# A change to a kernel

A Trainium2 kernel in raw Bass. Each change is traced through the code before it is run; then its result is given, and at the end why.

## The inputs

From the reference program:

~~~python
D_MODEL = 1024
BATCH = 1
SEQ = 256
DEPTH = 2
GRID_W = 64
CTX_LEN = 256
HEAD_DIM = 64
N_HEADS_A = 8
N_KV_A = 2
N_HEADS_B = 8
N_KV_B = 2
N_HEADS_N = 8
BRANCH_WIDTH = 8 * HEAD_DIM
N_BRANCHES = 3
Q_BLOCK = 128
WINDOW = 128
NA_ROWS = 8
NA_COLS = 16
ROPE_THETA = 10000.0
N_EXPERTS = 16
N_GROUPS = 4
EXPERTS_PER_GROUP = N_EXPERTS // N_GROUPS
TOP_K = 2
D_FF_EXPERT = 512
EPS = 1e-6
NEG_INF = -1e30
ATTN_SCALE = HEAD_DIM ** -0.5
IN_SPLITS = (N_HEADS_A * HEAD_DIM, N_KV_A * HEAD_DIM, N_KV_A * HEAD_DIM,
             N_HEADS_B * HEAD_DIM, N_KV_B * HEAD_DIM, N_KV_B * HEAD_DIM,
             N_HEADS_N * HEAD_DIM, N_HEADS_N * HEAD_DIM, N_HEADS_N * HEAD_DIM,
             N_BRANCHES * D_MODEL)
IN_COLS = sum(IN_SPLITS)
IN_OFFSETS = tuple(int(o) for o in np.cumsum(IN_SPLITS)[:-1])
kernel_name = 'hybrid_dit_parallel_attn_moe'
_drawn_inputs = setup_inputs
def setup_inputs(seed: int = 0) -> dict:
    key = jax.random.key(seed)
    ks = jax.random.split(key, 24)
    def nrm(k, shape, s):
        return jax.random.normal(k, shape, jnp.float32) * s
    return {
        'x': nrm(ks[0], (BATCH, SEQ, D_MODEL), 1.0),
        'c': nrm(ks[1], (BATCH, D_MODEL), 1.0),
        'ctx': nrm(ks[2], (BATCH, CTX_LEN, D_MODEL), 1.0),
        'c_ctx': nrm(ks[3], (D_MODEL,), 1.0),
        'w_mod': nrm(ks[4], (DEPTH, D_MODEL, 6 * D_MODEL), 0.5 * D_MODEL ** -0.5),
        'b_mod': nrm(ks[5], (DEPTH, 6 * D_MODEL), 0.02),
        'norm1': 1.0 + nrm(ks[6], (DEPTH, D_MODEL), 0.1),
        'norm2': 1.0 + nrm(ks[7], (DEPTH, D_MODEL), 0.1),
        'w_in': nrm(ks[8], (DEPTH, D_MODEL, IN_COLS), D_MODEL ** -0.5),
        'q_norm_a': 1.0 + nrm(ks[9], (DEPTH, HEAD_DIM), 0.1),
        'k_norm_a': 1.0 + nrm(ks[10], (DEPTH, HEAD_DIM), 0.1),
        'sink_b': nrm(ks[11], (DEPTH, N_HEADS_B), 1.0),
        'rpb_n': nrm(ks[12], (DEPTH, N_HEADS_N, 2 * NA_ROWS - 1, 2 * NA_COLS - 1), 0.5),
        'w_branch': nrm(ks[13], (DEPTH, N_BRANCHES, BRANCH_WIDTH, D_MODEL), BRANCH_WIDTH ** -0.5),
        'w_out': nrm(ks[14], (DEPTH, D_MODEL, D_MODEL), D_MODEL ** -0.5),
        'w_router': nrm(ks[15], (D_MODEL, N_EXPERTS), D_MODEL ** -0.5),
        'router_bias': nrm(ks[16], (N_EXPERTS,), 0.01),
        'w_e_gate': nrm(ks[17], (DEPTH, N_EXPERTS, D_MODEL, D_FF_EXPERT), D_MODEL ** -0.5),
        'w_e_up': nrm(ks[18], (DEPTH, N_EXPERTS, D_MODEL, D_FF_EXPERT), D_MODEL ** -0.5),
        'w_e_down': nrm(ks[19], (DEPTH, N_EXPERTS, D_FF_EXPERT, D_MODEL), D_FF_EXPERT ** -0.5),
        'final_norm': 1.0 + nrm(ks[20], (D_MODEL,), 0.1),
    }
def setup_inputs(seed=0):
    import zlib
    import numpy as np
    out = dict(_drawn_inputs(seed))
    spreads = {}
    factors = {'q_norm_a': 5.666, 'k_norm_a': 3.109, 'sink_b': 8.0}
    for name, (base, spread) in spreads.items():
        noise = np.random.default_rng([zlib.crc32(name.encode()), seed]).standard_normal(out[name].shape)
        drawn = base * np.exp(spread * noise) if base else spread * noise
        out[name] = jnp.asarray(drawn.astype(out[name].dtype))
    for name, factor in factors.items():
        out[name] = (out[name] * factor).astype(out[name].dtype)
    return out
~~~

## The kernel

This version passes the check below. Parts that the changes do not touch are left out, as marked.

~~~python
from contextlib import ExitStack
import concourse.bass as bass
from concourse import mybir
F32 = mybir.dt.float32
F16 = mybir.dt.float16
BF16 = mybir.dt.bfloat16
I32 = mybir.dt.int32
ALU = mybir.AluOpType
ACT = mybir.ActivationFunctionType
AX = mybir.AxisListType.X
P = 128
D = 1024
KD = D // P
L = 2
SEQ, CTX = 256, 256
NT = (SEQ + CTX) // P
NLAT = SEQ // P
DH = 64
H = 8
NB = 3
BW = H * DH
GRID_W = 64
CW = 512
NE = 16
NBIAS = 4
NPROB = 6
HALF = P // 2
# ... lines 28 to 30 left out
CAP = P
PASS = NE * CAP
# ... lines 33 to 38 stand in the diff
NEG = -1e30
A, B, N = range(NB)
# ... lines 41 to 51 left out
M_BAND = 0
M_COLWIN = M_BAND + NLAT * CW
M_COLS = M_COLWIN + SEQ
# ... lines 55 to 61 left out
    nq = len(queries(l))
# ... lines 63 to 74 left out
def half_mods(l):
    if l == 0:
        return [(0, j, s) for j in range(FIRST, NMOD) for s in range(2)] + [(1, j, s) for j in range(FIRST) for s in range(2)]
    return [(1, j, 0) for j in range(FIRST, NMOD)]
def late_mods(l):
    steps = {}
    for i, (lm, j, _) in enumerate(half_mods(l)):
# ... lines 82 to 88 stand in the diff
    if q < 2:
        return True
    return q % 2 == 0 if l == 0 else q < 2 + HEAVY[l]
def first_row(l, q):
    return sum(CAP if full_rows(l, i) else HALF for i in range(q))
def fulls(n):
    return sum(full_rows(*divmod(i, NE)) for i in range(n))
def y_stores(l, q):
    return sum(1 if full_rows(*divmod(i, NE)) else 2 for i in range(NE * l + q + 1) if i % 2 == q % 2)
def stored_before(l, q):
    return y_stores(l, q) - (1 if full_rows(l, q) else 2)
# ... lines 100 to 106 stand in the diff
    i, nq = 0, len(queries(l))
    for n in range(NB):
        uses.append(((f"wb{n}", l), 1000 + i + 2 * nq - 1))
        for half in range(2):
# ... lines 111 to 116 left out
def plan_units():
    sections, landed, held, place = [], {}, {}, []
    total, last, done = [0] * SLOTS, [None] * SLOTS, [-SLOTS] * SLOTS
    for l in range(L):
        order, late = [], set()
        for key, end in unit_uses(l):
            slot = min(range(SLOTS), key=lambda s: (done[s], s))
# ... lines 124 to 137 left out
def build(nc, t_in, out):
    x, c, ctx_in, c_ctx = t_in["x"], t_in["c"], t_in["ctx"], t_in["c_ctx"]
    sections, landed, held, place = plan_units()
# ... lines 141 to 144 left out
    with ExitStack() as es:
        def sb(name, shape, dt=F32):
            return es.enter_context(nc.sbuf_tensor(name + "_sb", shape, dt))
        def sem(name):
            return es.enter_context(nc.semaphore(name))
        ring = sb("ring", [P, SLOTS, KD, CW])
        X = sb("X", [P, NT, D])
        HT = sb("HT", [P, KD, NT * P])
        QR = sb("QR", [P, NB * 4 * NT * P])
        KR = sb("KR", [P, 6 * D])
        MB = sb("MB", [P, 4 * D])
# ... lines 156 to 162 stand in the diff
        rbias = sb("rbias", [P, NE])
        ssq = sb("ssq", [P, NT])
        rms = sb("rms", [P, NT])
        rstd = sb("rstd", [P, NT])
# ... lines 167 to 169 left out
        cT = sb("cT", [P, KD, 2])
# ... lines 171 to 180 left out
        slot_i = sb("slot_i", [P, 2, NT], I32)
        order = sb("order", [P, NE], I32)
        sp_idx = sb("sp_idx", [P, 1], I32)
# ... lines 184 to 189 stand in the diff
        WR = [ring[:, s] for s in range(SLOTS)]
        wdown = [ring[:, s].rearrange("p a b -> p (a b)").rearrange("p (k n) -> p k n", k=4) for s in range(SLOTS)]
        qT = [QR[:, b * 4 * NT * P:(b + 1) * 4 * NT * P].rearrange("p (j n) -> p j n", j=4) for b in range(NB)]
# ... lines 193 to 198 left out
        modb = MB[:, :].rearrange("p (s a n) -> p s a n", s=2, a=2)
# ... lines 200 to 214 left out
        bias = [WK[:, SEQ * i:SEQ * i + SEQ] for i in range(NBIAS)]
        probs = [MB[:, 520 * i:520 * i + CW + 1] for i in range(NPROB)]
        hn = [WK[:, D * i:D * i + D] for i in range(2)]
        PT = [WK[:, 1024 + 512 * i:1536 + 512 * i].rearrange("p (k q) -> p k q", k=4) for i in range(2)]
        sg = [WK[:, 512 * i:512 * i + 512] for i in range(2)]
        junk = [[MB[:, D * t:D * t + D] for t in range(NT)],
# ... lines 221 to 243 stand in the diff
        hg = [QR[:, D * i:D * i + D] for i in range(2)]
        hgT = [HT[:, 2 * i:2 * i + 2].rearrange("p a (b n) -> p (a b) n", b=4) for i in range(2)]
        esg = QR[:, 4096:4608]
# ... lines 247 to 252 left out
        w_in_slot = [sem(f"w_in_slot{s}") for s in range(SLOTS)]
        tab_in = sem("tab_in")
        const_in = sem("const_in")
# ... lines 256 to 268 stand in the diff
        mod_store = [sem(f"mod_store{i}") for i in range(4)]
        modb_in = sem("modb_in")
# ... lines 271 to 274 left out
        hn_ready = sem("hn_ready")
        h_tr = sem("h_tr")
        h_copied = sem("h_copied")
# ... lines 278 to 288 left out
        bias_ready = sem("bias_ready")
# ... lines 290 to 297 left out
        branch_mm = sem("branch_mm")
# ... lines 299 to 313 left out
        flag_ready = sem("flag_ready")
        hg_in = [sem(f"hg_in{i}") for i in range(2)]
        hg_tr = sem("hg_tr")
# ... lines 317 to 330 left out
        sp = [{n: sem(f"sp{l}_{n}") for n in (
            "onehot", "idx_mm", "idx", "pad", "rows_in", "w_in", "hg_tr", "hgT", "up_mm", "silu", "a", "a_tr", "aT",
            "down_mm", "y", "stored", "step")} for l in range(L)]
        def releases(key):
# ... lines 335 to 341 stand in the diff
            if key[0] == "expert":
                _, l, s = key
                done = (eg_mm, eu_mm, ed_mm)[s % 3]
# ... lines 345 to 351 left out
            if name.startswith("g"):
                n, half = int(name[1]), int(name[2])
# ... lines 354 to 361 left out
        def _(eng):
# ... lines 363 to 418 left out
            for l in range(L):
# ... lines 420 to 441 left out
                eng.wait_ge(flag_ready, l + 1)
                most = eng.value_load(flag[0:1, 0:1], min_val=0, max_val=NT * P)
                with eng.If(most > CAP):
# ... lines 445 to 447 left out
                    with eng.Fori(0, NT - 1) as r:
                        with eng.Fori(0, NE) as e:
                            n = r * NE + e
                            eng.wait_ge(q["onehot"], n + 1)
                            for j in range(3):
                                dst = wdown[2] if j == 2 else WR[j]
                                eng.dma_start(dst, expert_source(l, e, j)).then_inc(q["w_in"], 16)
                    eng.wait_ge(q["w_in"], 48 * NE * (NT - 1))
                    eng.wait_ge(q["stored"], 16 * NE * (NT - 1))
        @block.gpsimd
        def _(eng):
            dma = eng.dma_start
# ... lines 460 to 481 stand in the diff
            dma(wr[:, :, :], t_in["w_router"].rearrange("(k p) e -> p k e", p=P)).then_inc(const_in, 16)
            def load_gout(l, part):
# ... lines 484 to 486 left out
            for l in range(L):
                nq = len(queries(l))
                M0, M = before(att_pairs, l), len(att_pairs(l))
                for i, name in enumerate(("q_norm_a", "k_norm_a")):
                    dma(gq[:, i], t_in[name][l].unsqueeze(0).broadcast_to([P, DH])).then_inc(gq_in, 16)
                if l == 0:
                    eng.wait_ge(const_in, 80)
                eng.wait_ge(nat_copied, NAT[l])
                some = t_in["x"][:, 0:HALF].broadcast_to([first_row(l, NE) // HALF, HALF, D])
                dma(hs_d[l][0:first_row(l, NE)].rearrange("(c p) d -> c p d", p=HALF), some).then_inc(rows_set, 16)
# ... lines 497 to 524 stand in the diff
                    dma(h2_d[l][P * t:P * t + P], h2n[t]).then_inc(h2_store[t % 2], 16)
                eng.wait_ge(x_att, before(out_jobs, l) + 2 * nq)
# ... lines 527 to 536 left out
                def load_rows(q):
                    n = NE * l + q
                    rows = CAP if full_rows(l, q) else HALF
# ... lines 540 to 549 stand in the diff
                        load_rows(q + 3)
                    n = NE * l + q
                    eng.wait_ge(yd_lo, n + 1)
                    eng.wait_ge(yd_hi, fulls(n + 1))
                    if full_rows(l, q):
                        dma(y_d[l][first_row(l, q):first_row(l, q) + CAP], yd[q % 2]).then_inc(y_out[q % 2], 16)
                    else:
                        for half in range(2):
                            rows = slice(first_row(l, q), first_row(l, q) + HALF)
                            dma(y_d[l][rows, CW * half:CW * half + CW],
                                yd[q % 2][HALF * half:HALF * half + HALF, 0:CW]).then_inc(y_out[q % 2], 16)
# ... lines 561 to 570 left out
                with eng.If(most > CAP):
                    q = sp[l]
                    with eng.Fori(0, NT - 1) as r:
                        with eng.Fori(0, NE) as e:
# ... lines 575 to 583 left out
                            dma(y_d[l][bass.ds(row, CAP)], yd[0]).then_inc(q["stored"], 16)
                            eng.wait_ge(q["stored"], 16 * (n + 1))
# ... lines 586 to 588 left out
            dma(modb[:, 0, 0], t_in["final_norm"].unsqueeze(0).broadcast_to([P, D])).then_inc(const_in, 16)
            for t in range(NLAT):
                eng.wait_ge(hn_ready, NT * 3 + NLAT + t + 1)
                dma(out[0, P * t:P * t + P], hn[t % 2]).then_inc(out_store, 16)
            eng.wait_ge(out_store, 16 * NLAT)
        @block.scalar
        def _(eng):
# ... lines 596 to 598 left out
            eng.dma_start(tab[:, :], t_in["tab"]).then_inc(tab_in, 16)
            for t in range(NLAT):
                eng.dma_start(X[:, t], x[0, P * t:P * t + P]).then_inc(x_in, 16)
# ... lines 602 to 609 stand in the diff
                act(squares[t], X[:, t], ACT.Square, accum_out=ssq[:, t:t + 1]).then_inc(sq_done, 1)
                n_norm += 1
                eng.wait_ge(sq_done, n_norm)
                act(rms[:, t:t + 1], ssq[:, t:t + 1], ACT.Sqrt, bias=tab[:, T_EPS:T_EPS + 1], scale=1.0 / D)\
                    .then_inc(rms_done, 1)
            def copy_h(n, t):
                eng.wait_ge(h_tr, n + 1)
# ... lines 617 to 622 stand in the diff
            for l in range(L):
# ... lines 624 to 649 stand in the diff
                    nonlocal n_nat
                    eng.wait_ge(nat_tr, n_nat + 1)
                    src = bank[4 + n_nat % 2][:, :].rearrange("p (j q) -> p j q", j=4)
                    cols = slice(P * t, P * t + P)
                    if u == "kvab":
                        dst = KR[:, 0:1024].rearrange("p (j n) -> p j n", j=2)[:, :, cols]
                        act(dst, src[:, 0:2], ACT.Copy).then_inc(nat_copied, 1)
                    else:
                        dst = kT[N] if u == "kn" else qT["abn".index(u[1])]
                        act(dst[:, :, cols], src, ACT.Copy).then_inc(nat_copied, 1)
# ... lines 660 to 782 left out
                with eng.If(most > CAP):
# ... lines 784 to 786 left out
                    with eng.Fori(0, (NT - 1) * NE) as n:
                        eng.wait_ge(q["hg_tr"], n + 1)
                        for g in range(2):
                            src = bank[6 + g][:, :].rearrange("p (k q) -> p k q", k=4)
                            act(hgT[0][:, 4 * g:4 * g + 4], src, ACT.Copy).then_inc(q["hgT"], 1)
# ... lines 792 to 797 left out
        def _(eng):
            tt, ts, stt = eng.tensor_tensor, eng.tensor_scalar, eng.scalar_tensor_tensor
            steps = [0]
            def link(ins):
# ... lines 802 to 823 stand in the diff
                slot, count = landed["mod", lm, j]
                eng.wait_ge(w_in_slot[slot], count)
                if n >= 4:
                    eng.wait_ge(acc_used, n // 2 - 1)
# ... lines 828 to 831 left out
                stt(a, WR[slot][:, KD - 1], cT[:, KD - 1, strm:strm + 1], a, ALU.mult, ALU.add).then_inc(acc_ready, 1)
            def late_rows(l, m):
                lm, j, first, end = late_mods(l)[m]
# ... lines 835 to 855 stand in the diff
                nonlocal n_norm
                n_norm += 1
                eng.wait_ge(rms_done, n_norm)
                link(eng.reciprocal(rstd[:, t:t + 1], rms[:, t:t + 1]))
            def modulated(t, dst):
                nonlocal n_hn
                s = 0 if t < NLAT else 1
                inverse_root(t)
                if n_hn >= 2:
                    eng.wait_ge(h_tr, n_hn - 1)
# ... lines 866 to 878 stand in the diff
                def heads(v, k):
                    return v.rearrange("p (h d) -> p h d", h=k)
                def normed(pb, k, gain, scale_in_root):
# ... lines 882 to 884 left out
                    if scale_in_root:
                        ts(hss[:, 0:k], hss[:, 0:k], DH * EPS, None, ALU.add).then_inc(hms_done, 1)
                    else:
                        ts(hss[:, 0:k], hss[:, 0:k], 1.0 / DH, EPS, ALU.mult, ALU.add).then_inc(hms_done, 1)
# ... lines 889 to 1026 left out
                eng.wait_ge(merged, before(merge_jobs, l) + len(merge_jobs(l)))
                eng.wait_ge(gout_in, 32 * (2 * l + 1))
                for i, (t, half) in enumerate(out_jobs(l)):
# ... lines 1030 to 1032 left out
                    eng.wait_ge(out_mm, n + 1)
                    made = bank[i % 3][:, :]
                    link(tt(made, made, gout[:, s, cols], ALU.mult))
# ... lines 1036 to 1042 stand in the diff
                    return v.unsqueeze(2).broadcast_to([P, nq, k])
                R = [P, nq, NE]
                sc, sel, key, o1, o2, pos = (v[:, 0:nq] for v in (r_sc, r_sel, r_key, r_o1, r_o2, r_pos))
# ... lines 1046 to 1176 left out
                with eng.If(most > CAP):
# ... lines 1178 to 1180 left out
                    with eng.Fori(0, NT - 1) as r:
                        ts(posm[:, 0:nq], posm[:, 0:nq], -float(CAP), None, ALU.add).then_inc(q["step"], 1)
                        with eng.Fori(0, NE) as e:
# ... lines 1184 to 1198 left out
                            eng.wait_ge(q["stored"], 16 * n + 16)
                eng.wait_ge(gout_in, 32 * (2 * l + 2))
                def add_experts(t):
# ... lines 1202 to 1205 left out
                    link(tt(y0, y0, gout[:, 0 if t < NLAT else 1], ALU.mult))
                    tt(X[:, t], X[:, t], y0, ALU.add).then_inc(x_moe, 1)
                    eng.wait_ge(x_moe, NT * l + t + 1)
# ... lines 1209 to 1219 stand in the diff
            eng.wait_ge(const_in, 96)
            for t in range(NLAT):
                inverse_root(t)
                stt(hn[t], X[:, t], rstd[:, t:t + 1], modb[:, 0, 0], ALU.mult, ALU.mult).then_inc(hn_ready, 1)
        @block.tensor
        def _(eng):
            mm = eng.matmul
            def arrived(key):
                slot, n = landed[key]
                eng.wait_ge(w_in_slot[slot], n)
                return slot
            eng.wait_ge(cT_ready, 1)
            n_h = 0
            def transposes(src, dst, count):
                for k in range(count):
# ... lines 1235 to 1241 stand in the diff
                    eng.wait_ge(h_copied, 2 * (n_h - 1))
                for g in range(2):
                    ins = transposes(src[t % len(src)][:, CW * g:CW * g + CW], bank[4 + 2 * (t % 2) + g], 4)
                ins.then_inc(h_tr, 1)
# ... lines 1246 to 1280 stand in the diff
                    nonlocal n_nat
                    eng.wait_ge(nat_ready, n_nat + 1)
                    if n_nat - n_nat0 >= 2:
                        eng.wait_ge(nat_copied, n_nat - 1)
                    transposes(nat[n_nat % 2], bank[4 + n_nat % 2], 2 if u == "kvab" else 4).then_inc(nat_tr, 1)
                    n_nat += 1
# ... lines 1287 to 1300 stand in the diff
                        vs = sum(x[0] in ("vn", "kvab") for x in past)
# ... lines 1302 to 1307 stand in the diff
                    if j >= 2 and jobs[j - 2][0] != "vn":
                        transpose_nat(jobs[j - 2][0])
                for u, _ in jobs[-2:]:
# ... lines 1311 to 1317 left out
                for s in range(M + 3):
# ... lines 1319 to 1329 left out
                    if 0 <= d < M:
# ... lines 1331 to 1337 left out
                        for k in ks:
                            for side in range(2):
# ... lines 1340 to 1342 left out
                                dst = bank[5 + g % 2][DH * side:DH * side + DH, P * j:P * j + P]
# ... lines 1344 to 1346 left out
                    if 0 <= d < M:
                        b, t, j = pairs[d]
                        p = M0 + d
                        ks = range(0, NT) if t < NLAT else range(NLAT, NT)
                        eng.wait_ge(pt_copied, 2 * p)
                        for side in range(2):
                            eng.wait_ge(p_norm, 2 * p + side + 1)
                            for k in ks:
                                ins = mm(bank[3 + side][:, P * k:P * k + P],
                                         probs[(2 * p + side) % NPROB][:, P * k:P * k + P], ident,
                                         start=True, stop=True, is_transpose=True)
                            ins.then_inc(pt_tr, 1)
# ... lines 1359 to 1371 stand in the diff
                for i, (n, half, t) in enumerate(merge_jobs(l)):
                    i += before(merge_jobs, l)
# ... lines 1374 to 1383 left out
                    ins.then_inc(branch_mm, 1)
                    done = i - before(merge_jobs, l)
                    if done >= 2 and done % 2 == 0 and done <= halves:
                        row_sums(done // 2 - 1)
                if halves == len(merge_jobs(l)):
                    row_sums(halves // 2 - 1)
# ... lines 1390 to 1396 stand in the diff
                        ins = transposes(Y[:, t, CW * g:CW * g + CW], bank[4 + 2 * (t % 2) + g], 4)
                    ins.then_inc(y_tr, 1)
                def router(t):
                    eng.wait_ge(h_copied, 2 * (NT * (2 * l + 1) + t + 1))
# ... lines 1401 to 1404 left out
                for i, (t, half) in enumerate(out_jobs(l)):
                    slot = arrived((f"wo{half}", l))
                    eng.wait_ge(y_copied, 2 * (NT * l + t + 1))
                    if i >= 3:
                        eng.wait_ge(x_att, before(out_jobs, l) + i - 2)
# ... lines 1410 to 1564 left out
    masks = np.zeros((P, M_COLS), mybir.dt.np(BF16))
    tab[:, T_IDENT:T_IDENT + P] = np.eye(P)
    tok = np.arange(SEQ)
    half = DH // 2
# ... lines 1569 to 1573 left out
        rows = slice(P * t, P * t + P)
# ... lines 1575 to 1599 left out
        np.lib.stride_tricks.sliding_window_view(padded, GRID_W, axis=-1)[..., ::-1, :])
    arrays["tab"], arrays["masks"], arrays["tabh"] = tables()
    nc = bacc.Bacc("TRN2", target_bir_lowering=False, num_devices=1)
    t_in = {k: nc.dram_tensor(k, v.shape, mybir.dt.from_np(v.dtype), kind="ExternalInput").ap()
            for k, v in arrays.items()}
# ... lines 1605 to 1607 left out
~~~

## The check

Each version is built for the chip and then run in the instruction-level simulator with its race detector on. The run must end, and the outputs must be finite and agree with the reference within bounds. A version can fail by a data race, a semaphore race, a deadlock, NaN or inf, wrong values, a read of memory that it has not written, or a refusal by the build. The simulator fills memory that was never written with NaN and refuses most reads of bytes that still belong to an earlier tile.

## Change 1, to the kernel above

~~~diff
--- before.py
+++ after.py
@@ -33,6 +33,9 @@
 NMOD = 6 * D // CW
 RING = (0, 1, 3, 4, 2, 5)
 FIRST = 4
+FIRST_ORDER = (0, 2, 1, 3)
+LATE = NMOD - FIRST
+VEC = 3 * 2 * KD
 SLOTS = 6
 UNIT = KD * CW
 EPS = 1e-6
@@ -82,7 +85,7 @@
         steps.setdefault((lm, j), []).append(i)
     return [(lm, j, i[0], i[-1]) for (lm, j), i in steps.items()]
 def stored(l, j):
-    return NMOD * l + j - FIRST
+    return LATE * l + j - FIRST
 def before(jobs, l):
     return sum(len(jobs(x)) for x in range(l))
 def full_rows(l, q):
@@ -100,7 +103,7 @@
 def out_jobs(l):
     return [(t, half) for t in queries(l) for half in range(2)]
 def unit_uses(l):
-    uses, n = [(("mod", 0, j), j - FIRST) for j in range(FIRST if l == 0 else 0)], 0
+    uses, n = [(("mod", 0, j), i - FIRST) for i, j in enumerate(FIRST_ORDER) if l == 0], 0
     for u, tiles in proj_units(l):
         n += tiles
         uses.append(((u, l), n))
@@ -156,7 +159,7 @@
         WK = sb("WK", [P, 2 * D])
         tab = sb("tab", [P, T_COLS])
         tabh = sb("tabh", [P, H_COLS], F16)
-        masks = sb("masks", [P, M_COLS], BF16)
+        masks = sb("masks", [P, M_COLWIN + GRID_W], BF16)
         wr = sb("wr", [P, KD, NE])
         gq = sb("gq", [P, 2, DH])
         sink = sb("sink", [P, L, H])
@@ -184,6 +187,8 @@
         sp_pad = sb("sp_pad", [P, 1])
         cnt = sb("cnt", [P, 1])
         unit = sb("unit", [P, 3])
+        vec = sb("vec", [P, VEC])
+        modc = sb("modc", [P, L, 2, 2, KD])
         flag = sb("flag", [P, 1], I32)
         bank = [es.enter_context(nc.psum_tensor(f"bank{i}", [P, CW], F32)) for i in range(8)]
         ident = tab[:, T_IDENT:T_IDENT + P]
@@ -221,23 +226,14 @@
                 [WK[:, D * (t % 2):D * (t % 2) + D] for t in range(NT)],
                 [QR[:, 4 * D:5 * D], QR[:, 5 * D:6 * D], KR[:, 0:D], KR[:, D:2 * D]]]
         def bias_row(l, j):
-            if l == 0 and j < FIRST:
-                return QR[0:2, CW * j:CW * j + CW]
-            if l == 1 and j < FIRST:
-                return QR[0:2, 2 * D + CW * j:2 * D + CW * j + CW]
             if j < NMOD - 2:
                 return MB[0:2, D + CW * (j - FIRST):D + CW * (j - FIRST) + CW]
             return QR[0:2, CW * (j - NMOD + 2):CW * (j - NMOD + 2) + CW]
         def mod_out(l, j):
-            if l == 0 and j < FIRST:
-                return KR[0:2, 3 * D + CW * j:3 * D + CW * j + CW] if j < 2 else KR[0:2, CW * j:CW * j + CW]
-            if l == 1 and j < FIRST:
-                return MB[0:2, D + CW * j:D + CW * j + CW]
             return KR[0:2, 5 * D + CW * (j % 2):5 * D + CW * (j % 2) + CW]
-        def norm_row(l, i):
-            if i == 1:
-                return KR[0:2, 4 * D:5 * D]
-            return QR[0:2, D:2 * D] if l else KR[0:2, 2 * D:3 * D]
+        norm_row = KR[0:2, 4 * D:5 * D]
+        vec_rows = KR[0:VEC, 0:P]
+        diag = [WK[:, P * i:P * i + P] for i in range(2)]
         acc = [MB[:, CW * i:CW * i + CW] for i in range(2)] + [WK[:, D + CW * i:D + CW * i + CW] for i in range(2)]
         c_raw = HT[:, 0, 0:2 * KD].rearrange("p (s k) -> p s k", s=2)
         h2n = [QR[:, D * t:D * t + D] for t in range(NT)]
@@ -256,13 +252,15 @@
         x_in = sem("x_in")
         ctx_in_x = sem("ctx_in_x")
         c_in = sem("c_in")
-        bmod_in = sem("bmod_in")
-        late_in = [[sem(f"late_in{l}_{i}") for i in range(3)] for l in range(L)]
+        late_in = [[sem(f"late_in{l}_{i}") for i in range(2)] for l in range(L)]
         acc_ready = sem("acc_ready")
         acc_used = sem("acc_used")
         gq_in = sem("gq_in")
-        row_mm = sem("row_mm")
-        row_copied = sem("row_copied")
+        vec_in = sem("vec_in")
+        vec_tr = sem("vec_tr")
+        vec_ready = sem("vec_ready")
+        mod_col = sem("mod_col")
+        h_mod = sem("h_mod")
         cT_ready = sem("cT_ready")
         mod_mm = sem("mod_mm")
         mod_row = sem("mod_row")
@@ -335,7 +333,7 @@
             if key[0] == "mod":
                 _, l, j = key
                 if l == 0 and j < FIRST:
-                    return mod_mm, 2 * (j + 1)
+                    return mod_mm, FIRST_ORDER.index(j) + 1
                 phase = 1 if l and j >= FIRST else 0
                 return acc_ready, before(half_mods, phase) + 1 + next(
                     end for *block, first, end in late_mods(phase) if block == [l, j])
@@ -460,22 +458,26 @@
             def load_bmod(l, dst, first, done):
                 n = dst.shape[-1]
                 dma(dst, t_in["b_mod"][l, CW * first:CW * first + n].unsqueeze(0).broadcast_to([2, n])).then_inc(done, 16)
-            def load_norm(l, i, done):
-                dma(norm_row(l, i), t_in[("norm1", "norm2")[i]][l].unsqueeze(0).broadcast_to([2, D])).then_inc(done, 16)
+            def load_norm(l, done):
+                dma(norm_row, t_in["norm2"][l].unsqueeze(0).broadcast_to([2, D])).then_inc(done, 16)
             def store_mod(l, j):
-                eng.wait_ge(mod_row, NMOD * l + j + 1)
+                eng.wait_ge(mod_row, stored(l, j) + 1)
                 dma(mod_d[l, :, CW * j:CW * j + CW], mod_out(l, j)).then_inc(mod_store[stored(l, j) % 4], 16)
-            def mod_stored(count):
+            def mod_stored(l):
                 for i in range(4):
-                    eng.wait_ge(mod_store[i], 4 * (count - FIRST))
+                    eng.wait_ge(mod_store[i], 4 * LATE * (l + 1))
             def load_modb(l, first):
                 for s in range(2):
                     for a, part in ((0, first + 1), (1, first)):
                         dma(modb[:, s, a], mod_d[l, s, part * D:(part + 1) * D].unsqueeze(0).broadcast_to([P, D]))\
                             .then_inc(modb_in, 16)
-            load_bmod(0, QR[0:2, 0:2 * D], 0, bmod_in)
-            load_norm(0, 0, bmod_in)
-            dma(masks[:, :], t_in["masks"]).then_inc(const_in, 16)
+            dma(vec_rows[0:2 * KD], t_in["norm1"].rearrange("l (k p) -> (l k) p", p=P)).then_inc(vec_in, 16)
+            for l in range(L):
+                dma(vec_rows[2 * KD * (l + 1):2 * KD * (l + 2)], t_in["b_mod"][l, 0:2 * D].rearrange("(k p) -> k p", p=P))\
+                    .then_inc(vec_in, 16)
+            slot, count = landed["mod", 0, FIRST_ORDER[1]]
+            eng.wait_ge(w_in_slot[slot], count)
+            dma(masks[:, :], t_in["masks"][:, 0:M_COLWIN + GRID_W]).then_inc(const_in, 16)
             dma(tabh[:, :], t_in["tabh"]).then_inc(const_in, 16)
             dma(sink[:, :, :], t_in["sink_b"].unsqueeze(0).broadcast_to([P, L, H])).then_inc(const_in, 16)
             dma(rbias[:, :], t_in["router_bias"].unsqueeze(0).broadcast_to([P, NE])).then_inc(const_in, 16)
@@ -497,28 +499,20 @@
                 for n in range(NLAT * H):
                     i = n % NBIAS
                     eng.wait_ge(bias_in[i], 32 * ((l * NLAT * H + n) // NBIAS + 1))
-                    eng.tensor_tensor(bias[i], bias[i], masks[:, M_COLWIN:M_COLWIN + SEQ],
-                                      ALU.add).then_inc(bias_ready, 1)
+                    rows = bias[i].rearrange("c (i k) -> c i k", i=4)
+                    window = masks[:, M_COLWIN:M_COLWIN + GRID_W].unsqueeze(1).broadcast_to([P, 4, GRID_W])
+                    eng.tensor_tensor(rows, rows, window, ALU.add).then_inc(bias_ready, 1)
                 eng.wait_ge(pv_mm, M0 + M)
                 load_bmod(l, MB[0:2, D:4 * D], FIRST, late_in[l][0])
-                load_norm(l, 1, late_in[l][0])
+                load_norm(l, late_in[l][0])
                 G0 = before(merge_jobs, l)
                 eng.wait_ge(branch_mm, G0 + 2 * nq)
                 load_bmod(l, QR[0:2, 0:D], NMOD - 2, late_in[l][1])
-                if l == 0:
-                    load_norm(1, 0, late_in[0][1])
-                    for j in range(FIRST, NMOD - 1):
-                        store_mod(0, j)
-                    eng.wait_ge(branch_mm, G0 + 4 * nq)
-                    load_bmod(1, QR[0:2, 2 * D:4 * D], 0, late_in[0][2])
-                    store_mod(0, NMOD - 1)
-                    for j in range(FIRST):
-                        store_mod(1, j)
-                else:
-                    for j in range(FIRST, NMOD):
-                        store_mod(1, j)
-                mod_stored(2 * NMOD if l else NMOD + FIRST)
+                for j in range(FIRST, NMOD):
+                    store_mod(l, j)
+                mod_stored(l)
                 load_gout(l, 2)
+                eng.wait_ge(acc_used, before(half_mods, l + 1) // 2)
                 load_modb(l, 3)
                 for t in range(nq):
                     eng.wait_ge(hn_ready, NT * (2 * l + 1) + t + 1)
@@ -540,10 +534,6 @@
                     if q >= 2:
                         eng.wait_ge(hg_tr, n if q == 2 else n - 1)
                     dma(hg[q % 2][0:rows], hs_d[l][first_row(l, q):first_row(l, q) + rows]).then_inc(hg_in[q % 2], 16)
-                if l == 0:
-                    eng.wait_ge(flag_ready, 1)
-                    eng.wait_ge(hg_tr, 2)
-                    load_modb(1, 0)
                 load_rows(2)
                 for q in range(NE):
                     if q + 3 < NE:
@@ -602,8 +592,6 @@
             eng.wait_ge(c_in, 32)
             act(cT[:, :, :].rearrange("p k s -> p s k"), c_raw, ACT.Silu).then_inc(cT_ready, 1)
             eng.wait_ge(x_in, 16 * NLAT)
-            for t in range(NLAT):
-                eng.dma_start(X[:, NLAT + t], ctx_in[0, P * t:P * t + P]).then_inc(ctx_in_x, 16)
             n_norm = 0
             def norm_root(t, squares):
                 nonlocal n_norm
@@ -617,6 +605,15 @@
                 for g in range(2):
                     src = bank[4 + 2 * (t % 2) + g][:, :].rearrange("p (k q) -> p k q", k=4)
                     act(HT[:, 4 * g:4 * g + 4, P * t:P * t + P], src, ACT.Copy).then_inc(h_copied, 1)
+            def modulate_h(n, t):
+                eng.wait_ge(h_tr, n + 1)
+                strm = t // NLAT
+                for k in range(KD):
+                    src = bank[4 + 2 * (t % 2) + k // 4][:, P * (k % 4):P * (k % 4) + P]
+                    ins = act(HT[:, k, P * t:P * t + P], src, ACT.Identity, bias=modc[:, 1, 0, strm, k:k + 1],
+                              scale=modc[:, 1, 1, strm, k:k + 1])
+                    if k % 4 == 3:
+                        ins.then_inc(h_copied, 1)
             n_sq = 0
             n_nat = 0
             n_v = 0
@@ -624,26 +621,30 @@
                 nq = len(queries(l))
                 if l == 0:
                     eng.wait_ge(tab_in, 16)
-                for t in range(NT):
-                    if l == 0 and t == NLAT:
-                        eng.wait_ge(ctx_in_x, 16 * NLAT)
-                    if l:
+                    for s in range(2):
+                        if s:
+                            slot, count = landed["mod", 0, FIRST_ORDER[0]]
+                            eng.wait_ge(w_in_slot[slot], count)
+                            for t in range(NLAT):
+                                eng.dma_start(X[:, NLAT + t], ctx_in[0, P * t:P * t + P]).then_inc(ctx_in_x, 16)
+                            for t in range(NLAT):
+                                copy_h(t, t)
+                            eng.wait_ge(ctx_in_x, 16 * NLAT)
+                        for t in range(NLAT):
+                            norm_root(NLAT * s + t, junk[0])
+                    for t in range(NLAT, NT):
+                        copy_h(t, t)
+                else:
+                    eng.wait_ge(mod_col, 2 * FIRST)
+                    for t in range(NT):
                         eng.wait_ge(x_moe, t + 1)
-                    norm_root(t, junk[2 * l])
-                    if l and t:
-                        copy_h(NT * 2 * l + t - 1, t - 1)
-                if l == 0:
-                    for i in range(2 * FIRST):
-                        j, strm = divmod(i, 2)
-                        part, half = divmod(j, 2)
-                        eng.wait_ge(row_mm, i + 1)
-                        act(modb[:, strm, 1 - part, CW * half:CW * half + CW], bank[4 + i % 4][:, :], ACT.Copy)\
-                            .then_inc(row_copied, 1)
-                for t in range(NT - 1 if l else 0, NT):
-                    copy_h(NT * 2 * l + t, t)
+                        norm_root(t, junk[2])
+                        if t:
+                            modulate_h(NT * 2 + t - 1, t - 1)
+                    modulate_h(NT * 2 + NT - 1, NT - 1)
                 if l:
                     for i in range(4):
-                        eng.wait_ge(mod_store[i], 4 * NMOD)
+                        eng.wait_ge(mod_store[i], 4 * LATE)
                 jobs = proj_jobs(l)
                 late = []
                 def copy_nat(u, t):
@@ -802,22 +803,33 @@
                 ins.then_inc(dve_step, 1)
                 steps[0] += 1
                 eng.wait_ge(dve_step, steps[0])
-            def finish_row(l, j, row):
+            def finish_row(j, row):
                 part, half = divmod(j, 2)
-                if part in (1, 4):
-                    gain = norm_row(l, part // 4)[:, CW * half:CW * half + CW]
+                if part == 4:
                     link(row)
-                    stt(mod_out(l, j), mod_out(l, j), 1.0, gain, ALU.add, ALU.mult).then_inc(mod_row, 1)
+                    stt(mod_out(0, j), mod_out(0, j), 1.0, norm_row[:, CW * half:CW * half + CW], ALU.add, ALU.mult)\
+                        .then_inc(mod_row, 1)
                 else:
                     row.then_inc(mod_row, 1)
-            def first_row_of(j):
-                if j == 0:
-                    eng.wait_ge(bmod_in, 32)
-                eng.wait_ge(mod_mm, 2 * (j + 1))
-                row = mod_out(0, j)
-                made = [bank[j][HALF * side:HALF * side + 2, :] for side in range(2)]
-                link(tt(row, made[1], bias_row(0, j), ALU.add))
-                finish_row(0, j, tt(row, row, made[0], ALU.add))
+            def columns_of(l, j, sums):
+                part, half = divmod(j, 2)
+                both = [P, 2, KD // 2]
+                at = 2 * KD * (l + 1) + KD * part + KD // 2 * half
+                dst = modc[:, l, part, :, KD // 2 * half:KD // 2 * (half + 1)]
+                b = vec[:, at:at + KD // 2].unsqueeze(1).broadcast_to(both)
+                made = tt(dst, sums[:, 0:KD].rearrange("p (c s) -> p s c", s=2), b, ALU.add)
+                if part:
+                    link(made)
+                    at = KD * l + KD // 2 * half
+                    gain = vec[:, at:at + KD // 2].unsqueeze(1).broadcast_to(both)
+                    made = stt(dst, dst, 1.0, gain, ALU.add, ALU.mult)
+                made.then_inc(mod_col, 1)
+            def modulated_in_place(strm, ks):
+                eng.wait_ge(h_copied, 2 * NLAT * (strm + 1))
+                for k in ks:
+                    h = HT[:, k, NLAT * P * strm:NLAT * P * (strm + 1)]
+                    ts(h, h, modc[:, 0, 1, strm, k:k + 1], modc[:, 0, 0, strm, k:k + 1], ALU.mult, ALU.add)\
+                        .then_inc(h_mod, 1)
             def half_mod(l, i):
                 lm, j, strm = half_mods(l)[i]
                 n = before(half_mods, l) + i
@@ -835,21 +847,22 @@
                 if m == 0:
                     eng.wait_ge(late_in[l][0], 32)
                 if j == NMOD - 2:
-                    eng.wait_ge(late_in[l][1], 16 if l else 32)
-                if l == 0 and (lm, j) == (1, 0):
-                    eng.wait_ge(late_in[l][2], 16)
+                    eng.wait_ge(late_in[l][1], 16)
                 pair = (before(half_mods, l) + end) // 2
                 eng.wait_ge(acc_used, pair + 1)
-                if lm == l and j >= FIRST + 2:
+                if j < FIRST:
+                    columns_of(lm, j, bank[6 + pair % 2])
+                    return
+                if j >= FIRST + 2:
                     last_use = stored(lm, j - 2)
                     eng.wait_ge(mod_store[last_use % 4], 16 * (last_use // 4 + 1))
                 sums = [bank[6 + pair % 2][HALF * side:HALF * side + 2, :] for side in range(2)]
                 row = mod_out(lm, j)
                 if first < end:
                     link(tt(row, sums[1], bias_row(lm, j), ALU.add))
-                    finish_row(lm, j, tt(row, row, sums[0], ALU.add))
+                    finish_row(j, tt(row, row, sums[0], ALU.add))
                 else:
-                    finish_row(lm, j, tt(row, sums[end % 2], bias_row(lm, j), ALU.add))
+                    finish_row(j, tt(row, sums[end % 2], bias_row(lm, j), ALU.add))
             n_hn = 0
             n_norm = 0
             def inverse_root(t):
@@ -866,13 +879,26 @@
                 link(stt(dst, X[:, t], rstd[:, t:t + 1], modb[:, s, 0], ALU.mult, ALU.mult))
                 tt(dst, dst, modb[:, s, 1], ALU.add).then_inc(hn_ready, 1)
                 n_hn += 1
+            def scaled(t):
+                nonlocal n_hn
+                inverse_root(t)
+                if n_hn >= 2:
+                    eng.wait_ge(h_tr, n_hn - 1)
+                ts(diag[t % 2], ident, rstd[:, t:t + 1], None, ALU.mult).then_inc(hn_ready, 1)
+                n_hn += 1
             n_hsq, n_nat = 0, 0
-            for j in range(FIRST):
-                first_row_of(j)
-            for t in range(NT):
-                eng.wait_ge(row_copied, 2 * FIRST - 1 + t // NLAT)
-                modulated(t, hn[t % 2])
-            eng.wait_ge(tab_in, 16)
+            eng.wait_ge(vec_tr, 1)
+            eng.tensor_copy(vec[:, :], bank[4][:, 0:VEC]).then_inc(vec_ready, 1)
+            eng.wait_ge(vec_ready, 1)
+            for strm in range(2):
+                for t in range(NLAT):
+                    scaled(NLAT * strm + t)
+                for i in range(2 * strm, 2 * strm + 2):
+                    eng.wait_ge(mod_mm, i + 1)
+                    columns_of(0, FIRST_ORDER[i], bank[FIRST_ORDER[i]])
+                eng.wait_ge(mod_col, 2 * strm + 2)
+                modulated_in_place(0, range(KD // 2 * strm, KD // 2 * (strm + 1)))
+            modulated_in_place(1, range(KD))
             for l in range(L):
                 nq = len(queries(l))
                 eng.wait_ge(gq_in, 32 * (l + 1))
@@ -1036,7 +1062,7 @@
                     tt(X[:, t, cols], X[:, t, cols], made, ALU.add).then_inc(x_att, 1)
                     if half == 1:
                         if t == 0:
-                            eng.wait_ge(modb_in, 64 * (2 * l + 1))
+                            eng.wait_ge(modb_in, 64 * (l + 1))
                         modulated(t, h2n[t])
                 eng.wait_ge(x_att, before(out_jobs, l) + 2 * nq)
                 def bc(v, k):
@@ -1209,11 +1235,9 @@
                 if l == 0:
                     for t in range(NT):
                         add_experts(t)
-                        if t == 1:
-                            eng.wait_ge(modb_in, 64 * 2)
                         if t:
-                            modulated(t - 1, hn[(t - 1) % 2])
-                    modulated(NT - 1, hn[(NT - 1) % 2])
+                            scaled(t - 1)
+                    scaled(NT - 1)
                 else:
                     for t in range(NLAT):
                         add_experts(t)
@@ -1235,7 +1259,17 @@
                     ins = mm(dst[:, P * k:P * k + P], src[:, P * k:P * k + P], ident,
                              start=True, stop=True, is_transpose=True)
                 return ins
-            def transpose_h(t, src=hn):
+            def transpose_x(t):
+                nonlocal n_h
+                eng.wait_ge(hn_ready, n_h + 1)
+                if n_h >= 2 and t >= 2:
+                    eng.wait_ge(h_copied, 2 * (n_h - 1))
+                for k in range(KD):
+                    ins = mm(bank[4 + 2 * (t % 2) + k // 4][:, P * (k % 4):P * (k % 4) + P], X[:, t, P * k:P * k + P],
+                             diag[t % 2], start=True, stop=True)
+                ins.then_inc(h_tr, 1)
+                n_h += 1
+            def transpose_h(t, src):
                 nonlocal n_h
                 eng.wait_ge(hn_ready, n_h + 1)
                 if n_h >= 2 and t >= 2:
@@ -1246,35 +1280,30 @@
                 n_h += 1
             def modulation(j):
                 slot = arrived(("mod", 0, j))
-                for k in range(KD // 2):
-                    for side in range(2):
-                        ins = mm(bank[j][HALF * side:HALF * side + 2, :], cT[:, KD // 2 * side + k, :],
-                                 WR[slot][:, KD // 2 * side + k], start=(k == 0), stop=(k == KD // 2 - 1))
-                        if k == KD // 2 - 1:
-                            ins.then_inc(mod_mm, 1)
-            def spread_row(j):
-                eng.wait_ge(mod_row, j + 1)
-                for strm in range(2):
-                    i = 2 * j + strm
-                    if i >= 4:
-                        eng.wait_ge(row_copied, i - 3)
-                    mm(bank[4 + i % 4][:, :], ident[0:2, strm:strm + 1].broadcast_to([2, P]), mod_out(0, j),
-                       start=True, stop=True).then_inc(row_mm, 1)
-            for j in range(FIRST):
-                modulation(j)
-                if j == 0:
-                    eng.wait_ge(tab_in, 16)
-                else:
-                    spread_row(j - 1)
-            spread_row(FIRST - 1)
-            eng.wait_ge(row_copied, 2 * FIRST)
+                for c in range(KD // 2):
+                    for k in range(KD):
+                        ins = mm(bank[j][:, 2 * c:2 * c + 2], WR[slot][:, k, P * c:P * c + P], cT[:, k, :],
+                                 start=(k == 0), stop=(k == KD - 1))
+                ins.then_inc(mod_mm, 1)
+            eng.wait_ge(tab_in, 16)
+            eng.wait_ge(vec_in, 48)
+            mm(bank[4][:, 0:VEC], vec_rows, ident[0:VEC, 0:VEC], start=True, stop=True, is_transpose=True).then_inc(vec_tr, 1)
+            modulation(FIRST_ORDER[0])
+            eng.wait_ge(vec_ready, 1)
+            transpose_x(0)
+            transpose_x(1)
+            modulation(FIRST_ORDER[1])
+            modulation(FIRST_ORDER[2])
+            transpose_x(2)
+            transpose_x(3)
+            modulation(FIRST_ORDER[3])
             n_nat, n_v, n_all_att = 0, 0, 0
             for l in range(L):
                 nq = len(queries(l))
                 if l:
                     eng.wait_ge(yd_lo, NE * l)
                     eng.wait_ge(yd_hi, fulls(NE * l))
-                transpose_h(0)
+                    transpose_x(0)
                 jobs = proj_jobs(l)
                 n_nat0, n_v0 = n_nat, n_v
                 def transpose_nat(u):
@@ -1287,14 +1316,13 @@
                 for j, (u, t) in enumerate(jobs):
                     slot = arrived((u, l))
                     if j < NT:
-                        if j == 1:
-                            transpose_h(1)
-                        if j == 2:
-                            transpose_h(2)
-                            transpose_h(3)
-                        eng.wait_ge(h_copied, 2 * (NT * 2 * l + t + 1))
-                        if l == 0:
-                            eng.wait_ge(mod_row, FIRST)
+                        if l and j == 1:
+                            transpose_x(1)
+                        if l and j == 2:
+                            transpose_x(2)
+                            transpose_x(3)
+                        if l == 0 and t == 0:
+                            eng.wait_ge(mod_col, FIRST)
                     if j >= 4:
                         past = jobs[:j - 3]
                         nats = sum(x[0] != "vn" for x in past)
@@ -1302,6 +1330,10 @@
                         eng.wait_ge(nat_ready, n_nat0 + nats)
                         eng.wait_ge(v_used, n_v0 + vs)
                     for k in range(KD):
+                        if l == 0 and j < NT:
+                            eng.wait_ge(h_mod, KD * (t // NLAT) + k + 1)
+                        if l and j < NT and k % 4 == 0:
+                            eng.wait_ge(h_copied, 2 * (NT * 2 + t) + k // 4 + 1)
                         ins = mm(bank[j % 4][:, :], HT[:, k, P * t:P * t + P], WR[slot][:, k],
                                  start=(k == 0), stop=(k == KD - 1))
                     ins.then_inc(proj_mm, 1)
@@ -1359,13 +1391,23 @@
                 eng.wait_ge(o_copied, (M0 + M) // (H // 2))
                 def row_sums(pair):
                     n = before(half_mods, l) + 2 * pair
+                    dst = bank[6 + n // 2 % 2]
                     eng.wait_ge(acc_ready, n + 2)
                     if pair >= 2:
-                        done = sum(end // 2 <= pair - 2 for _, _, _, end in late_mods(l))
-                        eng.wait_ge(mod_row, before(late_mods, l) + FIRST + done)
+                        done = [j < FIRST for _, j, _, end in late_mods(l) if end // 2 <= pair - 2]
+                        eng.wait_ge(mod_row, LATE * l + done.count(False))
+                        if done.count(True):
+                            eng.wait_ge(mod_col, FIRST + done.count(True))
+                    if half_mods(l)[2 * pair][1] < FIRST:
+                        for side in range(2):
+                            for c in range(KD // 2):
+                                ins = mm(dst[:, 2 * c + side:2 * c + side + 1], acc[(n + side) % 4][:, P * c:P * c + P],
+                                         unit[:, 1:2], start=True, stop=True)
+                        ins.then_inc(acc_used, 1)
+                        return
                     for side in range(2):
                         strm = half_mods(l)[2 * pair + side][2]
-                        ins = mm(bank[6 + n // 2 % 2][HALF * side:HALF * side + 2, :], unit[:, 1 - strm:3 - strm],
+                        ins = mm(dst[HALF * side:HALF * side + 2, :], unit[:, 1 - strm:3 - strm],
                                  acc[(n + side) % 4], start=True, stop=True)
                     ins.then_inc(acc_used, 1)
                 halves = len(half_mods(l))
@@ -1390,7 +1432,8 @@
                 for t in range(nq):
                     eng.wait_ge(merged, before(merge_jobs, l) + len(merge_jobs(l)) - nq + t + 1)
                     if t == 1:
-                        eng.wait_ge(mod_row, 2 * NMOD if l else NMOD + FIRST)
+                        eng.wait_ge(mod_row, LATE * (l + 1))
+                        eng.wait_ge(mod_col, 2 * FIRST)
                     if t >= 2:
                         eng.wait_ge(y_copied, 2 * (NT * l + t - 1))
                     for g in range(2):
~~~

### Trace

1. Hunks in order.
- Constants `FIRST_ORDER`, `LATE` = 8, `VEC` = 48; `stored` becomes 8l + j − 4.
- `unit_uses`, `releases`: first mods in order 0,2,1,3; `mod_mm` rises once per mod.
- `masks` narrowed; new `vec`, `modc`, `vec_rows` (KR[0:48, 0:128]), `diag` (WK[:, 0:256]); new semaphores.
- GpSimd: `vec_rows` loads, window broadcast, 8 stores a layer, `acc_used` wait, `load_modb(1, 0)` removed.
- ScalarE: ctx load moved, `modulate_h`, `mod_store` wait now `4 * LATE`.
- VectorE: `columns_of`, `modulated_in_place`, `scaled`; the `tab_in` wait removed; `finish_row` writes `mod_out(0, j)`.
- TensorE: `transpose_x`, column-form `modulation` and `row_sums`, new projection waits.

2. `vec` path. Three DMAs give `vec_in` 48, matching the wait. The fp32 transpose writes bank[4][:, 0:48]; the copy waits `vec_tr`; `transpose_x(0)` overwrites bank 4 only after `eng.wait_ge(vec_ready, 1)`. Offsets: l=0, j=0 reads columns 16..19; l=1, j=3 reads 44..47, gain 12..15. All lie inside 48.
Does VectorE read `ident` unloaded now that its `tab_in` wait is gone? TensorE waits `tab_in` 16 before the transpose that raises `vec_tr`, which VectorE waits first. Covered.

3. Layer-0 start, run by hand. TensorE: mod 0 (`mod_mm` 1); x0, x1 need `hn_ready` 1, 2. ScalarE roots 0, 1; VectorE `scaled(0)`, `scaled(1)`. `copy_h(0)`, `copy_h(1)` bring `h_copied` to 4. `columns_of` j=0, 2 after `mod_mm` 1, 2; `mod_col` 2; the in-place pass on k 0..3 needs `h_copied` 4, present. `scaled(2)` waits `rms_done` 3 and `h_tr` 1, which frees `diag[0]`; `scaled(3)` waits `h_tr` 2. x2 waits `h_copied` 2, x3 waits 4, freeing banks 4/5 and 6/7. Mods 1, 3 fill `modc` k 4..7 before `mod_col` 4. No cycle forms.
`junk[0]` is MB and no longer collides with `modb` here; `diag` in WK is not touched by it.

4. Projections, l=0. `h_mod` counts 1..8 for stream 0 and 9..16 for stream 1; the wait `KD * (t // NLAT) + k + 1` matches. Stream 1 follows `h_copied` 8. Banks 0..3 are overwritten only after `mod_col` 4 at t == 0. For l=1, `h_copied` 2(8+t) + k//4 + 1 gives 17, 18 at t=0 and 23, 24 at t=3; `modulate_h` raises it at k=3 and 7, after 16 earlier increments.

5. PSUM flags. In `modulation` each column pair finishes k=0..7 before the next `start=True`. The Trainium skill, PSUM — Partial Sum Buffer, states that the first matmul clears bits and not data, so finished pairs survive. The one-column matmuls of `row_sums` each overwrite their own column 2c + side, matching `"p (c s) -> p s c"`. The slice `unit[:, 1 - strm:3 - strm]` puts column 1 in row `strm`, so column 1 is the ones column.

6. `row_sums` bank reuse. l=0 has 12 pairs. Pair 8 (bank 6) waits `mod_row` 7; pair 9 waits 8; pair 10 waits `mod_col` 5; pair 11 waits 6. l=1: ends 0..7, pair 2 waits 8 + 2, pair 3 waits 8 + 4. Each wait names the reader of the pair two back. The `y_tr` transposes at t == 1 into banks 6/7 wait `mod_row` 8(l+1) and `mod_col` 8, both final totals.

7. Stores. `store_mod` waits `mod_row` 1..8, then 9..16. Each `mod_store` semaphore reaches 32 after l=0 and 64 after l=1, equal to `4 * LATE * (l + 1)`. Row reuse at j=6 waits store 0; at l=1, j=11, `last_use` 13 waits semaphore 1 at 64. `mod_out(0, j)` equals `mod_out(l, j)`, since the function now ignores l. `load_modb(l, 3)` overwrites `acc[0..1]` in MB after `acc_used` 12, then 16, and the bias rows after all stores. `modb_in` is 64, then 128, as waited.

8. The ScalarE wait under `if l:`. Old value `4 * NMOD` = 48; new value 32. Did the meaning survive? Old indices: l=0, j=4..11 gave 0..7, and l=1, j=0..3 gave 8..11: 12 stores, 48 per semaphore, all issued during layer 0. The new code issues 8 during layer 0, 32 per semaphore. The wait covers the same event: layer-0 stores have read KR[0:2, 5D:6D] before ScalarE writes KR in layer 1. No disagreement remains.

9. Layer 0 to 1. `scaled(t)` writes `diag` in WK[:, 0:256], a subset of the old `hn[0]`; `diag[1]` now also lies there. `scaled(0)` (n_hn 8) waits `h_tr` 7, `scaled(1)` waits 8, `scaled(2)` waits 9, after x0 read `diag[0]`. `hn[0]` was first written at the same position as `scaled(0)`, so earlier WK users of those bytes are already finished by then. TensorE reads X[:, t] after `hn_ready`, which follows `add_experts(t)` and its `x_moe` wait. The next X write is `x_att`, behind later matmuls. `modulate_h` reads `modc[:, 1]` after `mod_col` 8.
The final `stt(hn[t], ...)` and the `final_norm` load are unchanged in count: `hn_ready` 4 + 4 + 4 + 2 = 14 = NT·3 + NLAT.

10. Removed block on GpSimd: waits `flag_ready` 1 and `hg_tr` 2 went with `load_modb(1, 0)`. `load_rows(2)` has its own `hg_tr` wait n for q == 2, which is 2 at l=0 and frees `hg[0]`. Layer 1 already ran without those waits. This load no longer writes MB after layer 0's `modb` reads; `junk[2]` lies in QR and KR.

11. Masks. The old window was 256 columns wide; the new code repeats the first `GRID_W` = 64 four times. `NA_COLS` windows depend, for a given query, on the key's column alone, period 64, so the values agree provided the table is periodic; the lines filling it are left out. The broadcast sits on a later dim of a read, with dim 0 still the partition.

12. Operands. `modc` scale and bias are fp32 [P,1] pointers, two of one dtype in `ts`. `columns_of` has one PSUM input. `stt(dst, dst, ...)` follows `link`. SBUF changes: +192 B `vec`, +256 B `modc`, −384 B `masks`, net +64 B per partition. `vec_rows` is read before KR's first projection copy, which follows later matmuls. The GpSimd wait on the second mod's landing depends only on the loader queue.

13. Weighing. Every recomputed count matches its producers and no cycle appears. The riskiest new access is `transpose_x(0)` overwriting bank 4 while `vec` is copied, closed by `eng.wait_ge(vec_ready, 1)`; next is `load_modb` over `acc`, closed by the `acc_used` wait. Residual risk lies in the omitted slot planning and table lines. The version is expected to pass.

Verdict before the run: it passes the check (chance of passing: 70 in 100).

### Result

The version passed the check. It also gave the right result on a Trainium2 chip.

## Why change 1 passed

A near version failed with a data race:

~~~text
RaceCondition: Single-core race (core 0)
WRITE(MB_sb) without proper synchronization with prior op READ(MB_sb) which is PE instruction #1342, but this WRITE is only synchronized with PE instructions through #1317. The current op is SDMA packets on SWDGE queue 0 (qPoolDynamic) engines 0,1,2,3,4,5,6,7,8,9,10,11,12,13,14,15 (#24 on engine 0).
Prior Instruction I-7895 :  PE Matmult wait:S[mod_row]>=7 out=[dt.float32@bank6_set:[[512, 128], [1, 1]]] in=[dt.float32@unit_sb_set+1:[[3, 128], [1, 1]], dt.float32@MB_sb_set:[[4096, 128], [1, 128]]] start_tensor_calc=True stop_tensor_calc=True tile_size=(128, 128) tile_position=(0, 0) 
[cut]
~~~

From that version to this one:

~~~diff
--- before.py
+++ after.py
@@ -513,4 +513,5 @@
                 mod_stored(l)
                 load_gout(l, 2)
+                eng.wait_ge(acc_used, before(half_mods, l + 1) // 2)
                 load_modb(l, 3)
                 for t in range(nq):
~~~

The place most likely to break is `load_modb(l, 3)` on GpSimd. It fills `modb`, a view of all of MB, while `acc[0]` and `acc[1]` are MB[:, 0:1024], read by the `row_sums` matmuls.

The rule comes from the code: a DMA over MB[:, 0:1024] must be ordered after the last matmul that reads the `acc[0]` or `acc[1]` it overwrites. Before the change, `mod_stored` gave that order, since layer 0 also ran `store_mod(1, j)` for j < FIRST, behind the last pair. After it, only j = 4..11 are stored, which covers pairs 0..7 of 12. Pairs 8..11 end in `columns_of` and store nothing.

The line `eng.wait_ge(acc_used, before(half_mods, l + 1) // 2)` closes the gap: 24 // 2 = 12 in layer 0, 32 // 2 = 16 in layer 1, the full counts. The Trainium skill, PSUM — Partial Sum Buffer, states that matmuls complete in program order and that an increment attached to the instruction fires on completion, so one increment per pair covers all its matmuls, eight in each of pairs 8..11 of layer 0 and two in every other pair.

The near version lacks only this line. Its message names a SWDGE write to `MB_sb`, the first `load_modb` DMA (into `modb[:, 0, 0]`, the only one of the four that writes MB[:, 0:1024]), against I-7895: wait `mod_row` >= 7, one output column in bank 6, 128 columns of MB from offset 0. That is pair 8 (n = 16, `acc[0]`, c = 0), the first pair no store covers.

The trace in hindsight. Step 7 decided it: `load_modb(l, 3)` follows `acc_used` 12, then 16, and both counts hold. Step 13 ranked this access second, behind bank 4; the near version's run shows the wait is needed. Step 6's "Pair 8 (bank 6) waits `mod_row` 7" matches I-7895.



Two steps rested on left-out lines for a value. Step 5 inferred the ones column of `unit` from a slice; step 11 assumed the window table has period 64. The pass and the right result on the chip settle those two value doubts and the slot planning named in step 13.

To carry over. When a change stops storing some results, check which overwrites of a shared buffer were ordered only through those stores' waits. Each such overwrite needs another order after the last reader, here a wait on the readers' own semaphore at its full count.
